# A change to a kernel

A Trainium2 kernel in Tile. Each change is traced through the code before it is run; then its result is given, and at the end why.

## The inputs

From the reference program:

~~~python
D_MODEL = 1024
BATCH = 1
SEQ = 1024
DEPTH = 2
DEC_BATCH = 1
DEC_SEQ = 32
PAST_LEN = 1024
CHUNK = 64
N_MIXERS = 2
N_SSM_LAYERS = (DEPTH + 1) // 2
N_ATTN_LAYERS = DEPTH // 2
SSM_GROUP = 16
SSM_GROUPS = D_MODEL // SSM_GROUP
SSM_STATE = 64
DT_MIN = 1e-3
DT_MAX = 1e-1
N_HEADS = 16
N_KV_HEADS = 4
HEAD_DIM = 64
ATTN_WIDTH = N_HEADS * HEAD_DIM
KV_WIDTH = N_KV_HEADS * HEAD_DIM
IDX_HEADS = 8
IDX_DIM = 64
TOPK_MAX = 256
Q_BLOCK = 128
ROT_DIM = HEAD_DIM // 4
ROPE_THETA = 500000.0
OFF_K = ATTN_WIDTH
OFF_V = OFF_K + KV_WIDTH
OFF_QI = OFF_V + KV_WIDTH
OFF_KI = OFF_QI + IDX_HEADS * IDX_DIM
OFF_WI = OFF_KI + IDX_DIM
IN_COLS = OFF_WI + IDX_HEADS
D_FF = 2816
CONV_W = 3
EPS = 1e-6
NEG = -1e30
kernel_name = "hybrid_s5_dsa_convffn_stream_step"
~~~

The reference program's inputs, by name, type and shape:

~~~text
x_prompt: float32 [1, 1024, 1024]
x_sample: float32 [1, 32, 1024]
state_ssm_re: float32 [1, 1, 64, 64]
state_ssm_im: float32 [1, 1, 64, 64]
cache_k: float32 [1, 1, 1024, 4, 64]
cache_v: float32 [1, 1, 1024, 4, 64]
cache_kidx: float32 [1, 1, 1024, 64]
cache_conv: float32 [2, 1, 2, 2816]
norm_mix: float32 [2, 1024]
norm_ffn: float32 [2, 1024]
ssm_lambda_re: float32 [1, 64, 64]
ssm_lambda_im: float32 [1, 64, 64]
ssm_log_dt: float32 [1, 64]
ssm_b_re: float32 [1, 64, 64, 16]
ssm_b_im: float32 [1, 64, 64, 16]
ssm_c_re: float32 [1, 64, 16, 64]
ssm_c_im: float32 [1, 64, 16, 64]
ssm_d: float32 [1, 1024]
ssm_w_glu: float32 [1, 1024, 2048]
ssm_b_glu: float32 [1, 2048]
attn_w_in: float32 [1, 1024, 2120]
attn_q_norm: float32 [1, 64]
attn_k_norm: float32 [1, 64]
attn_w_o: float32 [1, 1024, 1024]
ffn_w_up: float32 [2, 1024, 5632]
ffn_conv_w: float32 [2, 3, 2816]
ffn_conv_b: float32 [2, 2816]
ffn_w_down: float32 [2, 2816, 1024]
~~~

## The kernel

This version passes the check below. Parts that the changes do not touch are left out, as marked.

~~~python
import math
from contextlib import ExitStack, contextmanager
import numpy as np
import concourse.bass as bass
import concourse.tile as tile
from concourse import mybir
F32 = mybir.dt.float32
F32R = mybir.dt.float32r
I32 = mybir.dt.int32
AF = mybir.ActivationFunctionType
ALU = mybir.AluOpType
AX = mybir.AxisListType
PS = bass.MemoryType.PSUM
P = 128
D = 1024
KD = D // P
# ... lines 17 to 19 left out
BLK = 352
# ... lines 21 to 37 left out
MAGF = 12582912.0
# ... lines 39 to 44 left out
class Trunk:
    def __init__(self, tc, ctx, I, O):
        self.tc, self.nc, self.I, self.O = tc, tc.nc, I, O
        nc = self.nc
        self.const = ctx.enter_context(tc.tile_pool(name="const", bufs=1, reuse_waits="tile"))
        self.xp = ctx.enter_context(tc.tile_pool(name="xp", bufs=1, reuse_waits="tile"))
        self.ident = self.const.tile([P, P], F32, name="ident")
        nc.sync.dma_start(self.ident, I["c_ident"])
        self.ones = self.const.tile([P, 1], F32, name="ones")
        nc.vector.memset(self.ones, 1.0)
# ... lines 55 to 61 left out
        nc, I = self.nc, self.I
# ... lines 63 to 79 left out
    def ps(self, tag="mm"):
        return self.psp.tile([P, 512], F32, tag=tag, name="ps_" + tag, bufs={"mm": 6, "aux": 2, "s": 3, "t": 4, "o": 1}[tag])
    def open_psum(self, ctx):
        self.psp = ctx.enter_context(self.tc.tile_pool(name="psp", bufs=1, space=PS, reuse_waits="tile"))
    def load_vectors(self, pool):
        nc, I = self.nc, self.I
# ... lines 86 to 97 left out
        at = 0
# ... lines 99 to 107 left out
        for t in range(nt):
            n = min(P, total - t * P)
            ps = self.ps("aux")
            nc.tensor.transpose(ps[:, :n], rows[:n, t, :], self.ident[:n, :n])
# ... lines 112 to 115 left out
    def weight(self, view, pool=False):
# ... lines 117 to 122 left out
        if pool:
            nc.gpsimd.tensor_scalar(hi, raw, 1.0, 0.0, op0=ALU.mult, op1=ALU.add)
            nc.gpsimd.tensor_sub(lo, raw, hi.bitcast(F32))
        else:
            nc.scalar.copy(hi, raw)
            nc.vector.tensor_sub(lo, raw, hi.bitcast(F32))
        return hi, lo
    def product(self, ps, terms):
        nc = self.nc
        n = len(terms)
        for i, (wh, wl, xh, xl) in enumerate(terms):
# ... lines 134 to 136 left out
    def rsqrt(self, y, m, tmp, iters=3):
# ... lines 138 to 140 left out
        nc.vector.tensor_scalar(yi, yi, -1.0, float(MAGIC), op0=ALU.mult, op1=ALU.add)
        for _ in range(iters):
            nc.vector.tensor_mul(tmp, y, y)
            nc.vector.scalar_tensor_tensor(tmp, tmp, -0.5, m, op0=ALU.mult, op1=ALU.mult)
            nc.vector.scalar_tensor_tensor(y, tmp, 1.5, y, op0=ALU.add, op1=ALU.mult)
    def norm_block(self, b, gname, g0):
# ... lines 147 to 162 left out
        ps = self.ps("aux")
        for j, o in enumerate(range(0, BLK, P)):
            n = min(P, BLK - o)
            nc.tensor.matmul(ps[:n, j : j + 1], acc[:, o : o + n], self.ones, start=True, stop=True)
# ... lines 167 to 170 left out
        for j, o in enumerate(range(0, BLK, P)):
            n = min(P, BLK - o)
            nc.vector.tensor_scalar(ms[:n, j : j + 1], ps[:n, j : j + 1], 1.0 / D, EPS, op0=ALU.mult, op1=ALU.add)
        self.rsqrt(rs, ms, tm)
        pb = self.ps("aux")
        PX = (1, 3, 5)
        for j, o in enumerate(range(0, BLK, P)):
            n = min(P, BLK - o)
            nc.tensor.matmul(pb[:, o : o + n], rs[:n, j : j + 1].to_broadcast([n, P]), self.ident[:n, :n], start=True, stop=True)
        for k in range(KD):
            xn = self.sm.tile([P, BLK], F32, tag="nxn", name="nxn", bufs=self.nx)
            nc.vector.scalar_tensor_tensor(xn, self.xt[:, k, sl], self.col(gname, g0 + k), pb[:, :BLK], op0=ALU.mult, op1=ALU.mult)
            nc.scalar.copy(self.xh[k][:, sl], xn)
# ... lines 184 to 186 left out
    def load_x(self, raw, m):
        nc = self.nc
        for t0 in range(0, 9, 4):
            ps = self.ps("aux")
            n = min(4, 9 - t0) * P if t0 < 8 else TS
            for t in range(t0, min(t0 + 4, 9)):
                c = P if t < 8 else TS
                nc.tensor.transpose(ps[:, (t - t0) * P : (t - t0) * P + c], raw[:c, t], self.ident[:c, :c])
            nc.any.tensor_copy(self.xt[:, m, t0 * P : t0 * P + n], ps[:, :n])
    def store_block(self, pool, b):
# ... lines 197 to 200 left out
        for o, n in [(o, min(P, e - o)) for o in range(b * BLK, e, P)] + ([(TP, TS)] if b == NB - 1 else []):
            row = pool.tile([P, D], F32, tag="yrow", name="yrow", bufs=2)
            for h in range(2):
                ps = self.ps()
                for k in range(4):
                    nc.tensor.transpose(ps[:n, k * P : (k + 1) * P], self.xt[:, 4 * h + k, o : o + n], self.ident)
                nc.scalar.copy(row[:n, h * 512 : (h + 1) * 512], ps[:n, :])
            nc.sync.dma_start(yp[o : o + n] if o < TP else ys[:n], row[:n])
    def exp(self, pool, dst, x):
# ... lines 210 to 216 left out
        nc.vector.tensor_scalar(k, r, 1.0 / math.log(2.0), MAGF, op0=ALU.mult, op1=ALU.add)
        nc.vector.tensor_scalar_sub(k, k, MAGF)
        l2h = 0.693359375
        nc.vector.scalar_tensor_tensor(r, k, -l2h, r, op0=ALU.mult, op1=ALU.add)
        nc.vector.scalar_tensor_tensor(r, k, l2h - math.log(2.0), r, op0=ALU.mult, op1=ALU.add)
        nc.vector.tensor_scalar_mul(q, r, 1.0 / 5040.0)
        for c in (720.0, 120.0, 24.0, 6.0, 2.0, 1.0):
            nc.vector.scalar_tensor_tensor(q, q, 1.0 / c, r, op0=ALU.add, op1=ALU.mult)
        nc.vector.tensor_scalar_add(ki, k, 127.0)
        nc.vector.tensor_single_scalar(ki, ki, 23, op=ALU.logical_shift_left)
        nc.vector.scalar_tensor_tensor(dst, q, 1.0, ki.bitcast(F32), op0=ALU.add, op1=ALU.mult)
# ... lines 228 to 239 left out
    def ssm_loads(self, tmp):
        nc, I = self.nc, self.I
        G, N = 64, 64
        lam = tmp.tile([G, 2, N], F32, name="lam")
        ldt = tmp.tile([G, 1], F32, name="ldt")
# ... lines 245 to 247 left out
        hin = tmp.tile([G, 2, N], F32, name="hin")
        dsk = tmp.tile([G, 16], F32, name="dsk")
        gn = tmp.tile([G, 16], F32, name="gn")
        bb = tmp.tile([G, 3, N, 16], F32, name="bb")
        cc = tmp.tile([G, 16, 3, N], F32, name="cc")
# ... lines 253 to 259 left out
        for r, nm in enumerate(("re", "im", "re")):
# ... lines 261 to 268 left out
        for r, nm in enumerate(("re", "im", "re")):
            nc.sync.dma_start(cc[:, :, r], I["ssm_c_" + nm][0])
        return dict(lam=lam, ldt=ldt, hin=hin, dsk=dsk, gn=gn, bb=bb, cc=cc, x=x, xs=xs)
    def ssm_params(self, pool, tmp, ld):
        nc, I = self.nc, self.I
        G, N = 64, 64
        small = [G, N]
# ... lines 276 to 281 left out
        dt = tmp.tile([G, 1], F32, name="dt")
# ... lines 283 to 291 left out
        nc.vector.tensor_scalar(k, th, 1.0 / (2 * math.pi), MAGF, op0=ALU.mult, op1=ALU.add)
        nc.vector.tensor_scalar_sub(k, k, MAGF)
# ... lines 294 to 299 left out
        nc.vector.scalar_tensor_tensor(t1, k, -w1, th, op0=ALU.mult, op1=ALU.add)
        nc.vector.scalar_tensor_tensor(t1, k, -w2, t1, op0=ALU.mult, op1=ALU.add)
        nc.vector.scalar_tensor_tensor(r, k, -w3, t1, op0=ALU.mult, op1=ALU.add)
        nc.vector.tensor_sub(rl, t1, r)
        nc.vector.scalar_tensor_tensor(rl, k, -w3, rl, op0=ALU.mult, op1=ALU.add)
# ... lines 305 to 307 left out
        nc.vector.scalar_tensor_tensor(cs, r, -1.0, r, op0=ALU.mult, op1=ALU.max)
        nc.scalar.activation(sn, sn, AF.Sin)
        nc.scalar.activation(cs, cs, AF.Sin, scale=-1.0, bias=halfpi[:G])
        self.exp(tmp, mg, mg)
        pr = tmp.tile([G, 9, N], F32, name="pr")
        pi = tmp.tile([G, 9, N], F32, name="pi")
# ... lines 314 to 320 left out
        fr = tmp.tile([G, 1, N], F32, name="fr")
        fi = tmp.tile([G, 1, N], F32, name="fi")
# ... lines 323 to 331 left out
        nc.vector.tensor_mul(fi[:, 0], pi[:, 1], lre)
        nc.vector.tensor_mul(t2, nre, lim)
        nc.vector.tensor_sub(fi[:, 0], fi[:, 0], t2)
        nc.vector.tensor_mul(fi[:, 0], fi[:, 0], den)
        for n in (1, 2, 4):
            yr = pr[:, n : n + 1].to_broadcast([G, n, N])
            yi = pi[:, n : n + 1].to_broadcast([G, n, N])
            self.cmul(tmp, pr[:, n + 1 : 2 * n + 1], pi[:, n + 1 : 2 * n + 1], pr[:, 1 : n + 1], pi[:, 1 : n + 1], yr, yi)
        tr = tmp.tile([G, 34, 2, N], F32, tag="tr", name="tr")
        t = self.cmul(tmp, None, None, pr[:, 0:8], pi[:, 0:8], fr.to_broadcast([G, 8, N]), fi.to_broadcast([G, 8, N]))
        nc.vector.tensor_sub(tr[:, 0:8, 0], t[0], t[1])
        nc.scalar.copy(tr[:, 0:8, 1], tr[:, 0:8, 0])
        nc.vector.tensor_add(tr[:, 8:16, 1], t[2], t[3])
        nc.scalar.mul(tr[:, 8:16, 0], tr[:, 8:16, 1], -1.0)
        for h in range(2):
            nc.scalar.copy(tr[:, 16:24, h], pr[:, 1:9])
            nc.scalar.mul(tr[:, 24:32, h], pi[:, 1:9], -1.0)
        m8 = tmp.tile(small, F32, name="m8")
        nc.vector.tensor_mul(m8, mg, mg)
        nc.vector.tensor_mul(m8, m8, m8)
        for h in range(2):
            nc.vector.tensor_mul(tr[:, 32, h], m8, m8)
        nc.vector.tensor_copy(tr[:, 33], hin)
        smt = pool.tile([P, 34, G], F32, name="smt")
        slot = lambda s: 7 - s if s < 8 else (23 - s if s < 16 else s)
        for b0 in range(0, 34, 8):
            ps = self.ps()
            n = min(8, 34 - b0)
            for s in range(b0, b0 + n):
                o = slot(s) - b0
                nc.tensor.transpose(ps[:, o * G : (o + 1) * G], tr[:, s].rearrange("g h n -> g (h n)"), self.ident[:G, :G])
            nc.any.tensor_copy(smt[:, b0 : b0 + n], ps[:, : n * G].rearrange("p (s g) -> p s g", g=G))
        ka = float(np.round(4 / math.pi * 2**11) / 2**11)
        kb = 4 / math.pi - ka
        ra = tmp.tile(small, F32R, name="ra")
        rb = tmp.tile(small, F32, name="rb")
        pt = tmp.tile(small, F32, name="pt")
        st = tmp.tile(small, F32, name="st")
        t3 = tmp.tile(small, F32, name="t3")
        nc.vector.tensor_copy(ra, r)
        raf = ra.bitcast(F32)
        nc.vector.tensor_sub(rb, r, raf)
        nc.vector.tensor_scalar_mul(pt, raf, ka)
        nc.vector.tensor_scalar(t3, pt, MAGF, MAGF, op0=ALU.add, op1=ALU.subtract)
        nc.vector.tensor_sub(pt, pt, t3)
        nc.vector.tensor_scalar_mul(st, rl, 4 / math.pi)
        nc.vector.scalar_tensor_tensor(st, rb, 4 / math.pi, st, op0=ALU.mult, op1=ALU.add)
        nc.vector.scalar_tensor_tensor(st, raf, kb, st, op0=ALU.mult, op1=ALU.add)
        wo = tmp.tile([P, 3, 2, N], F32R, name="wo")
        wof = wo.bitcast(F32)
# ... lines 382 to 392 stand in the diff
        for r in range(3):
            nc.gpsimd.tensor_mul(bb[:, r], bb[:, r], gn.rearrange("g (n q) -> g n q", n=1).to_broadcast([G, N, 16]))
        bst, bsw, ca, cb = (pool.tile([P, G, 16], F32, name=n, tag=n) for n in ("bst", "bsw", "ca", "cb"))
        for dst, src, r0, perm, scale in (
            (bst, bb, 0, True, None), (bsw, bb, 1, True, None), (ca, cc, 0, False, sgn), (cb, cc, 1, False, None)):
            for h in range(2):
                ps = self.ps()
                for q in range(8):
                    if perm:
                        v = src.rearrange("g r n q -> g (r n) q")[:, r0 * N : (r0 + 2) * N, 8 * h + q]
                    else:
                        v = src.rearrange("g q r n -> g q (r n)")[:, 8 * h + q, r0 * N : (r0 + 2) * N]
                    nc.tensor.transpose(ps[:, q * G : (q + 1) * G], v, self.ident[:G, :G])
                o = dst[:, :, 8 * h : 8 * h + 8].rearrange("p g q -> p q g")
                i = ps.rearrange("p (q g) -> p q g", g=G)
                if scale is None:
                    nc.scalar.copy(o, i)
                else:
                    nc.scalar.mul(o, i, scale)
        dsg = tmp.tile([G, 16], F32, name="dsg")
        nc.vector.tensor_mul(dsg, dsk, gn)
        ps = self.ps()
        nc.tensor.transpose(ps[:16, :G], dsg, self.ident[:G, :G])
        dg = pool.tile([16, G], F32, name="dg")
        nc.vector.tensor_copy(dg, ps[:16, :G])
        flat = "g a b c -> g (a b c)"
        ld["free"] = bb.rearrange(flat), cc.rearrange(flat), tr.rearrange("g a b c -> g (a b c)")
        return dict(smt=smt, wo=wo, bst=bst, bsw=bsw, ca=ca, cb=cb, dg=dg)
    def _fill(self, pool, name, shape, v):
        t = pool.tile(shape, F32, name=name)
        self.nc.vector.memset(t, v)
        return t
    def ssm_input(self, tmp, ld, uT, wo):
        nc, I = self.nc, self.I
        x, xs = ld["x"], ld["xs"]
        ss = tmp.tile([P, KD, 8], F32, name="ss")
        ms = tmp.tile([P, 9], F32, name="msx")
        rs = tmp.tile([P, 9], F32, name="rsx")
        tm = tmp.tile([P, 9], F32, name="tmx")
        nc.vector.memset(ms[:, 8:9], 1.0)
        n = TS + 16
        junk = tmp.tile([P, 8, P], F32, tag="junk", name="junk", bufs=2)
        nc.scalar.activation(junk[:n].rearrange("p j f -> p (j f)"), xs, AF.Square, accum_out=ms[:n, 8:9])
        for o in range(KD):
            junk = tmp.tile([P, 8, P], F32, tag="junk", name="junk", bufs=2)
            nc.scalar.activation(junk, x[o], AF.Square)
            nc.vector.tensor_reduce(ss[:, o], junk, axis=AX.X, op=ALU.add)
        nc.vector.tensor_reduce(ms[:, 0:8], ss.rearrange("p o j -> p j o"), axis=AX.X, op=ALU.add)
        nc.vector.tensor_scalar(ms, ms, 1.0 / D, EPS, op0=ALU.mult, op1=ALU.add)
        self.rsqrt(rs, ms, tm)
        us = tmp.tile([n, D], F32, name="us")
        nc.vector.tensor_scalar_mul(us, xs, rs[:n, 8:9])
        u, um = [], []
        for o in range(KD):
            t = self.xp.tile([P, 8, 8, 16], F32, tag="xl", name="u", bufs=KD)
            (nc.gpsimd if o % 3 == 2 else nc.vector).tensor_mul(
                t.rearrange("p g j q -> p j g q"), x[o].rearrange("p j (g q) -> p j g q", q=16),
                rs[:, 0:8].rearrange("p (j a b) -> p j a b", a=1, b=1).to_broadcast([P, 8, 8, 16]))
            u.append(t)
        with self.tc.tile_pool(name="usd", bufs=1, space=bass.MemoryType.DRAM) as dp:
            usd = dp.tile([n, D], F32, name="usd")
            nc.sync.dma_start(usd, us)
            um = tmp.tile([96, 4, 8, 16], F32, name="um")
            v = usd.rearrange("(c j) (t g q) -> c t g j q", j=8, t=4, q=16)
            for c in range(6):
                for t in range(4):
                    nc.sync.dma_start(um[16 * c : 16 * c + 16, t], v[c, t])
        ps = self.ps("aux")
        for t in range(4):
            nc.tensor.transpose(ps[:, 96 * t : 96 * t + 96], um[:, t].rearrange("p j q -> p (j q)"), self.ident[:96, :96])
        nc.scalar.copy(uT, ps[:, :384].rearrange("p (t c g) -> p t c g", c=6, g=16))
        ws = []
        for o in range(KD):
            t = self.xp.tile([16, 3, P], F32R, tag="xh", name="wog", bufs=KD)
            for h in range(2):
                nc.gpsimd.dma_start(t[8 * h : 8 * h + 8], wo[64 * h + 8 * o : 64 * h + 8 * o + 8])
            ws.append(t)
        return u, ws
    def ssm(self):
        nc, I, O = self.nc, self.I, self.O
        C = 134
        with ExitStack() as ctx:
# ... lines 475 to 482 stand in the diff
                tz = [pool.tile([P, 8, P], F32, name=f"tz{i}") for i in range(2)]
                m8s = [pool.tile([P, 8, C], F32, name=f"m8{i}") for i in range(2)]
                sel = pool.tile([16, 3, 3 * C], F32R, name="sel")
                sraw = tmp.tile([16, 3, 3 * C], F32, name="sraw")
                nc.scalar.dma_start(sraw, I["c_sel"])
                nc.scalar.copy(sel, sraw)
                uT = pool.tile([P, 4, 6, 16], F32, name="uT")
                for t in tz:
                    nc.gpsimd.memset(t, 0.0)
                for t in m8s:
                    nc.gpsimd.memset(t[:, :, 0:6:5], 0.0)
                par = self.ssm_params(pool, tmp, ld)
                u, wo = self.ssm_input(tmp, ld, uT, par["wo"].rearrange("p v h n -> p v (h n)"))
            smt = par["smt"]
            mq = self._fill(pool, "mq", [P, 1], -0.25)
            sc2 = pool.tile([P, 1], F32, name="sc2")
            bi2 = pool.tile([P, 1], F32, name="bi2")
# ... lines 500 to 505 stand in the diff
            def taps(o):
                gs = slice(8 * o, 8 * o + 8)
                bc = lambda v: v.rearrange("p d (g q) -> p g d q", q=1).to_broadcast([P, 8, 8, 16])
                bg = lambda v: v.rearrange("p g (d q) -> p g d q", d=1).to_broadcast([P, 8, 8, 16])
                ix = wk.tile([P, 8, 8, 16], F32, tag="ix", name="ix", bufs=2)
                tt = wk.tile([P, 8, 8, 16], F32, tag="tt", name="tt", bufs=1)
                nc.gpsimd.tensor_mul(tt, bc(smt[:, 8:16, gs]), bg(par["bsw"][:, gs]))
                nc.vector.tensor_mul(ix, bc(smt[:, 0:8, gs]), bg(par["bst"][:, gs]))
                nc.vector.tensor_add(ix, ix, tt)
                cp = wk.tile([P, 8, 9, 16], F32, tag="cp", name="cp", bufs=2)
                tt = wk.tile([P, 8, 8, 16], F32, tag="tt", name="tt", bufs=1)
                nc.gpsimd.tensor_mul(tt, bc(smt[:, 24:32, gs]), bg(par["cb"][:, gs]))
                nc.scalar.copy(cp[:, :, 0, :], par["ca"][:, gs])
                nc.vector.tensor_mul(cp[:, :, 1:9, :], bc(smt[:, 16:24, gs]), bg(par["ca"][:, gs]))
                nc.vector.tensor_add(cp[:, :, 1:9, :], cp[:, :, 1:9, :], tt)
                cps = wk.tile([P, 8, 8, 16], F32, tag="cps", name="cps", bufs=2)
                nc.sync.dma_start(cps[0:64], cp[64:128, :, 1:9, :])
                nc.sync.dma_start(cps[64:128], cp[0:64, :, 1:9, :])
                m8 = m8s[o % 2]
                for a, b in ((1, 5), (6, C)):
                    nc.gpsimd.tensor_scalar(
                        m8[:, :, a:b], smt[:, 32, gs].rearrange("p (g c) -> p g c", c=1).to_broadcast([P, 8, b - a]), 1.0, 0.0, op0=ALU.mult, op1=ALU.add)
                return dict(ix=ix, cp=cp, cps=cps, m8=m8, tz=tz[o % 2], inm=[])
            def maps(o, d):
                ix, cp = d["ix"], d["cp"]
                gs = slice(8 * o, 8 * o + 8)
                kr = wk.tile([16, 8, P], F32, tag="kr", name="kr", bufs=1)
                dgi = wk.tile([16, 8, 16], F32, tag="dgi", name="dgi", bufs=1)
                nc.gpsimd.tensor_mul(
                    dgi, self.ident[:16, :16].rearrange("p (g q) -> p g q", g=1).to_broadcast([16, 8, 16]),
                    par["dg"][:, gs].rearrange("p (g q) -> p g q", q=1).to_broadcast([16, 8, 16]))
                for h in range(2):
                    ps = self.ps("aux")
                    for g in range(4):
                        nc.tensor.matmul(ps[:16, g * P : (g + 1) * P], ix[:, 4 * h + g, 7], cp[:, 4 * h + g, 0:8, :], start=True, stop=True)
                    nc.scalar.copy(kr[:, 4 * h : 4 * h + 4], ps[:16].rearrange("p (g s) -> p g s", s=P))
                nc.gpsimd.tensor_add(kr[:, :, 0:16], kr[:, :, 0:16], dgi)
                for j in range(8):
                    nc.sync.dma_start(d["tz"][16 * j : 16 * j + 16, :, 16 * j : P], kr[:, :, 0 : P - 16 * j])
                for h in range(2):
                    inm = wk.tile([P, 4, 192], F32, tag="inm", name="inm", bufs=3)
                    ps = self.ps("aux")
                    for g in range(4):
                        nc.tensor.transpose(ps[:, g * P : (g + 1) * P], ix[:, 4 * h + g].rearrange("p d q -> p (d q)"), self.ident)
                    v = ps.rearrange("p (g s) -> p g s", s=P)
                    nc.scalar.copy(inm[:, :, 0:P], v)
                    nc.scalar.copy(inm[:, :, P:192], v[:, :, 0:64])
                    d["inm"].append(inm)
            def angles(o, s):
                g0 = G0[s]
                ng = min(3, 8 - g0)
                W, W2 = ng * C, W3(ng)
# ... lines 558 to 570 stand in the diff
                nc.scalar.activation(cos, v3(pb), AF.Abs)
                nc.scalar.activation(sin, v3(pb), AF.Abs, bias=mq)
                nc.scalar.activation(cos, cos, AF.Sin, scale=-2 * math.pi, bias=self.halfpi)
                nc.scalar.activation(sin, sin, AF.Sin, scale=sc2, bias=bi2)
                pu = self.ps()
                for g in range(ng):
                    nc.tensor.transpose(pu[:, g * P : (g + 1) * P], u[o][:, g0 + g].rearrange("p j q -> p (j q)"), self.ident)
                ut = wk.tile([P, 3, C], F32, tag="ut", name="ut", bufs=3)[:, :ng]
                a = o % 2 * 8 + g0
                nc.gpsimd.tensor_copy(ut[:, :, 0:6], uT[:, o // 2, :, a : a + ng].rearrange("p c g -> p g c"))
                nc.scalar.copy(ut[:, :, 6:], pu[:, : ng * P].rearrange("p (g c) -> p g c", c=P))
                return dict(o=o, s=s, g0=g0, ng=ng, gg=gg, v3=v3, cs=cs, cos=cos, sin=sin, ut=ut)
            def states(d, w):
                g0, ng, ut, v3 = w["g0"], w["ng"], w["ut"], w["v3"]
                p1, p2 = self.ps(), self.ps()
                for g in range(ng):
                    inm = d["inm"][(g0 + g) // 4][:, (g0 + g) % 4]
                    nc.tensor.matmul(p1[:, g * C : (g + 1) * C], inm[:, 0:P], ut[:, g], start=True, stop=True)
                    nc.tensor.matmul(p2[:, g * C : (g + 1) * C], inm[:, 64:192], ut[:, g], start=True, stop=True)
                ga = wk.tile([P, 3, C], F32, tag="ga", name="ga", bufs=2)[:, :ng]
                gb = wk.tile([P, 3, C], F32, tag="gb", name="gb", bufs=1)[:, :ng]
                nc.scalar.copy(ga[:, :, 0], smt[:, 33, w["gg"]])
                gc = ga[:, :, 1:]
                nc.vector.tensor_mul(gc, v3(p1)[:, :, 1:], w["cos"][:, :, 1:])
                nc.vector.tensor_mul(gb[:, :, 1:], v3(p2)[:, :, 1:], w["sin"][:, :, 1:])
                nc.vector.tensor_add(gc, gc, gb[:, :, 1:])
                en = wk.tile([P, 3, C], F32, tag="en", name="en", bufs=2)[:, :ng]
                nc.vector.tensor_tensor_scan(flat(en), flat(d["m8"][:, g0 : g0 + ng]), flat(ga), 0.0, op0=ALU.mult, op1=ALU.add)
                pp = wk.tile([P, 2, 3, C + 1], F32, tag="pp", name="pp", bufs=2)[:, :, :ng]
                pc, pq = pp[:, 0], pp[:, 1]
                nc.gpsimd.memset(pp[:, :, :, 0:1], 0.0)
                nc.vector.tensor_mul(pp[:, :, :, 1:], en.rearrange("p (s g) c -> p s g c", s=1).to_broadcast([P, 2, ng, C]), w["cs"])
                nc.gpsimd.tensor_copy(fcs[:, :, :, w["gg"]].rearrange("p s f g -> p s g f"), pp[:, :, :, 5 : C + 1 : C - 5])
                w["pc"], w["pq"] = pc, pq
            yo = {}
            def outputs(d, w):
                o, g0, ng, ut = w["o"], w["g0"], w["ng"], w["ut"]
                if g0 == 0:
                    yo[o] = wk.tile([P, 8, C], F32, tag="yo", name="yo", bufs=2)
                py = self.ps()
                for g in range(ng):
                    oy = py[:, g * C : (g + 1) * C]
                    nc.tensor.matmul(oy, d["tz"][:, g0 + g], ut[:, g], start=True, stop=False)
                    nc.tensor.matmul(oy, d["cp"][:, g0 + g, 1:9, :].rearrange("p d q -> p (d q)"), w["pc"][:, g, 0:C], start=False, stop=False)
                    nc.tensor.matmul(oy, d["cps"][:, g0 + g].rearrange("p d q -> p (d q)"), w["pq"][:, g, 0:C], start=False, stop=True)
                nc.scalar.copy(yo[o][:, g0 : g0 + ng], w["v3"](py))
            def rows(o):
                last = o == KD - 1
                zo = wk.tile([P, 8, C], F32, tag="cp" if last else "zo", name="zo", bufs=2 if last else 1)
                for i in range(8):
# ... lines 621 to 624 left out
                x = wk.tile([P, T], F32, tag="zt", name="zt", bufs=1)
# ... lines 626 to 628 left out
                nc.scalar.copy(xh, x)
# ... lines 630 to 636 left out
            for i, (o, s) in enumerate(subs):
# ... lines 638 to 645 left out
                if o + 1 < KD:
                    if s == 0:
                        ops[o + 1] = taps(o + 1)
                        if o == KD - 2:
                            first = self.glu_first(pool, wk)
                    if s == 1:
                        maps(o + 1, ops[o + 1])
                    if (o, s) == (1, 2):
                        self.load_vectors(wk)
            outputs(ops[KD - 1], ws[len(subs) - 1])
            ps = self.ps("aux")
            nc.tensor.matmul(ps[:, :P], fcs[:, 0].rearrange("p f g -> p (f g)"), self.ident, start=True, stop=False)
            nc.tensor.matmul(ps[:, :P], fcs[:, 1].rearrange("p f g -> p (f g)"), swap, start=False, stop=True)
            fin = wk.tile([P, P], F32, tag="dgi", name="fin", bufs=1)
            nc.vector.tensor_copy(fin, ps[:, :P])
            for f, nm in enumerate(("sample", "prompt")):
                nc.gpsimd.dma_start(O["ssm_re_" + nm][0, 0], fin[64 * f : 64 * f + 64, 0:64])
                nc.gpsimd.dma_start(O["ssm_im_" + nm][0, 0], fin[64 * f : 64 * f + 64, 64:128])
            rows(KD - 1)
            first()
    def glu_weight(self, new, m, half, e=None):
        nc = self.nc
        w = self.I["ssm_w_glu"][0].rearrange("(k g q) f -> q g k f", g=8, q=16)
        c = half * D + m * P
        raw, hi, lo = (new(i) for i in range(3))
        for k in range(KD):
            (e or nc.sync).dma_start(raw[:, k], w[:, :, k, c : c + P])
        nc.scalar.copy(hi, raw)
        nc.vector.tensor_sub(lo, raw, hi.bitcast(F32))
        return hi, lo
    def glu_first(self, pool, wk):
        nc = self.nc
        rooms = (((wk, "tt", 1), (pool, "bst", 1), (pool, "bsw", 1)), ((wk, "ix", 2), (pool, "ca", 1), (pool, "cb", 1)))
        def new(half):
            def tile(i):
                p, tag, bufs = rooms[half][i]
                return p.tile([P, KD, P], F32R if i else F32, tag=tag, name=f"g{i}", bufs=bufs)
            return tile
        ws = [self.glu_weight(new(half), 0, half, nc.gpsimd if half else None) for half in range(2)]
        def products():
            self.first = [[self.ps()[:, :BLK] for _ in ws] for _ in range(NB)]
            for ks in (range(KD - 1), (KD - 1,)):
                for b in range(NB):
                    for ps, w in zip(self.first[b], ws):
                        self.glu_part(ps, w, b, ks)
        return products
    def glu_part(self, ps, w, b, ks):
        nc = self.nc
        hi, lo = w
        sl = slice(b * BLK, (b + 1) * BLK)
        for k in ks:
            xh, xl = self.xh[k][:, sl], self.xl[k][:, sl]
            nc.tensor.matmul(ps, hi[:, k], xh, start=(k == 0), stop=False)
            nc.tensor.matmul(ps, hi[:, k], xl, start=False, stop=False)
            nc.tensor.matmul(ps, lo[:, k], xh, start=False, stop=(k == KD - 1))
    def glu(self, after_block):
        nc, I = self.nc, self.I
        xp = I["x_prompt"][0].rearrange("(t p) f -> p t f", p=P)
        with self.tc.tile_pool(name="glu", bufs=2, reuse_waits="tile") as gp:
            def weight(m, half):
                def tile(i):
                    n = f"gw{m % 2}" if i else "graw"
                    return gp.tile([P, KD, P], F32R if i else F32, tag=n, name=n, bufs=4 if i else 2)
                return self.glu_weight(tile, m, half, nc.gpsimd if m == 1 and half else None)
            def residual(m):
                raw = gp.tile([P, 9, P], F32, tag="xcol", name="xcol")
                nc.sync.dma_start(raw[:, 0:8], xp[:, :, m * P : (m + 1) * P])
                self.loaded = nc.sync.dma_start(raw[:TS, 8], I["x_sample"][0, :, m * P : (m + 1) * P]).ins
                return raw
            gp.tile([P, KD, P], F32R, tag="gw0", name="gw0", bufs=4)
            gp.tile([P, P - 24], F32, name="pad", bufs=1)
            for m in range(KD):
                if m != 1:
                    ws = [weight(max(m, 1), half) for half in range(2)]
                x = residual(m)
                if m == AHEAD:
                    self.behind.append(self.loaded)
                for b in range(NB):
                    sl = slice(b * BLK, (b + 1) * BLK)
                    if m:
                        pa, pg = sums = [self.ps()[:, :BLK] for _ in ws]
                        for ps, w in zip(sums, ws):
                            self.glu_part(ps, w, b, range(KD))
                    else:
                        pa, pg = self.first[b]
                    if b == 0:
                        self.load_x(x, m)
                    sg = gp.tile([P, BLK], F32, tag="sg", name="sg")
                    nc.scalar.activation(sg, pg, AF.Sigmoid, bias=self.col("b_glu", KD + m))
                    nc.vector.scalar_tensor_tensor(sg, pa, self.col("b_glu", m), sg, op0=ALU.add, op1=ALU.mult)
                    nc.vector.tensor_add(self.xt[:, m, sl], self.xt[:, m, sl], sg)
                    if m == KD - 1:
                        after_block(b)
    def project(self, ps, t, w, kw, a, b):
        o, n = self.toks[t]
        for k in range(KD):
            hi, lo = w[k // kw]
            c = k % kw
            xh, xl = self.xh[k][:, o : o + n], self.xl[k][:, o : o + n]
            self.nc.tensor.matmul(ps, xh, hi[:, c, a:b], start=(k == 0), stop=False)
            self.nc.tensor.matmul(ps, xh, lo[:, c, a:b], start=False, stop=False)
            self.nc.tensor.matmul(ps, xl, hi[:, c, a:b], start=False, stop=(k == KD - 1))
    def open_spares(self):
        rooms = (
            ("nacc0", ("cosk", 144), ("sink", 144), ("gaink", 64)),
            ("nacc1", ("wi", 72), ("ksh", 32), ("ksl", 32), ("rki", 32), ("ki0", 128)),
            ("nsq", ("cosq", 144), ("sinq", 144), ("gainq", 64)),
            ("nsq", ("ssk", 36), ("krs", 36), ("tmk", 36), ("wc0", 1), ("wc1", 1), ("ki1", 128)),
            ("nxn", ("rot", 192), ("fold", 128)),
            ("nxn", ("qs", 256)),
        )
        self.spares, self.turns = {}, {"ki": 0}
        for tag, *parts in rooms:
            t = self.sm.tile([P, BLK], F32, tag=tag, name="room", bufs={"nsq": self.nq, "nxn": self.nx}.get(tag, 1))
            o = 0
            for name, n in parts:
                self.spares[name] = t[:, o : o + n]
                for late, early in (("ssq", "fold"), ("tmq", "wi")):
                    if name == early:
                        self.spares[late] = t[:, o : o + 144]
                o += n
    def spare(self, name, shape):
        v = self.spares[name]
        if len(shape) == 2:
# ... lines 770 to 782 left out
    def split_rows(self, hi, lo, ps):
        nc = self.nc
        nc.scalar.copy(hi, ps)
        nc.vector.tensor_sub(lo, ps, hi.bitcast(F32))
    def stack(self, dst, ps):
        nc = self.nc
        nc.scalar.copy(dst, ps)
        nc.vector.tensor_sub(dst[64:128], ps[64:128], dst[64:128].bitcast(F32))
    def attn_inputs(self, ctx):
        nc, I = self.nc, self.I
# ... lines 793 to 800 left out
        W = I["attn_w_in"][0].rearrange("(k p) f -> p k f", p=P)
# ... lines 802 to 811 left out
        with ExitStack() as pctx:
# ... lines 813 to 816 left out
            for nm, src in (("q", "attn_q_norm"), ("k", "attn_k_norm")):
                g = self.spare("gain" + nm, [64])
                nc.sync.dma_start(g, I[f"attn_{nm}_norm"][0:1].to_broadcast([P, 64]))
                c, s = (self.spare(n + nm, [NT, 16]) for n in ("cos", "sin"))
                row = lambda a, b: g[:, a:b].rearrange("p (t c) -> p t c", t=1).to_broadcast([P, NT, b - a])
# ... lines 822 to 840 left out
    def index_scores(self, ip, W, OQI, OKI, cos, sin, sc):
        nc, I, O = self.nc, self.I, self.O
# ... lines 843 to 850 left out
        tab = lambda v, t, n, h: v[:n, t : t + 1].to_broadcast([n, h, 16])
        def keys(t, ps):
            o, n = self.toks[t]
            ki = self.spare(self.turn("ki"), [2, 64])
            nc.scalar.copy(ki[:n], ps[:n, 0:64].rearrange("p (d c) -> p d c", d=1).to_broadcast([n, 2, 64]))
            nc.scalar.mul(wi[:n, t], ps[:n, 64:72], 8.0**-0.5)
            self.rotary(nc.vector, rki[:n], ki[:n], tab(cos, t, n, 2), tab(sin, t, n, 2))
            nc.sync.dma_start((O["kidx_prompt"][0, 0, o : o + n] if t < 8 else O["kidx_sample"][0, 0]), ki[:n, 0])
            def rest():
                pt = self.ps("aux")
                nc.tensor.transpose(pt[:, :n], ki[:n].rearrange("p d c -> p (d c)"), self.ident[:n, :n])
# ... lines 862 to 866 left out
        def queries(t, ps, h0):
            n = self.toks[t][1]
            qi = ip.tile([P, 4, 2, 64], F32, tag="qi", name="qi", bufs=2)
            nc.scalar.copy(qi[:n], ps[:n, :256].rearrange("p (h d c) -> p h d c", d=1, c=64).to_broadcast([n, 4, 2, 64]))
            self.rotary(nc.vector, rqi[:n], qi[:n].rearrange("p h d c -> p (h d) c"), tab(cos, t, n, 8), tab(sin, t, n, 8))
            def rest():
                pt = self.ps("aux")
                for h in range(4):
                    nc.tensor.transpose(pt[:, h * n : (h + 1) * n], qi[:n, h].rearrange("p d c -> p (d c)"), self.ident[:n, :n])
# ... lines 876 to 888 left out
        def prompt_logits(t, q, h0, hs):
            for h in hs:
                for c0 in range(0, ext[t], 512):
# ... lines 892 to 897 left out
                    else:
                        nc.vector.scalar_tensor_tensor(s, r, g, s, op0=ALU.mult, op1=ALU.add)
        wk = [(0, 3), (3, 6), (6, 8)]
        wa = [self.weight(W[:, a:b, OQI + 256 : OKI + 72]) for a, b in wk]
# ... lines 902 to 916 left out
        sums = []
# ... lines 918 to 931 left out
        def sample_split(j, kr):
            pt = self.ps("aux")
            for i in range(2):
                nc.tensor.transpose(pt[:, i * P : (i + 1) * P], kr[:, i].rearrange("p d c -> p (d c)"), self.ident)
            k2 = ip.tile([P, 2, 264], F32R, tag="raw", name="k2", bufs=RB)
            self.split_rows(k2[:, 0, 0:256], k2[:, 1, 0:256], pt[:, 0:256])
            for i, own in enumerate((ksh, ksl)):
                nc.scalar.copy(k2[:, i, 256:264], own[:, 8 * j : 8 * j + 8])
            return k2
        def sample_sum(j, rs):
# ... lines 942 to 945 left out
            if j == 3:
                s8 = ip.tile([P, 264], F32, tag="r", name="s8", bufs=3)
                nc.scalar.copy(s8, sums[0][:, 0:264])
# ... lines 949 to 966 left out
        for i, (t, h0) in enumerate(todo):
# ... lines 968 to 990 left out
    def select(self, mp, wk, sc):
# ... lines 992 to 999 left out
        junk = [wk.tile([P, T], BF, tag="r", name="junk", bufs=3) for _ in range(3)]
# ... lines 1001 to 1003 left out
        for i, nm in enumerate(("cnt", "need", "thr", "key", "m", "cand", "up", "val", "x")):
# ... lines 1005 to 1007 left out
        for i, t in enumerate(ts):
            nc.vector.memset(d["thr"][:, i : i + 1], 2 * K - ext[t] if i < ns else K)
        def count(x):
            for i, t in enumerate(ts):
# ... lines 1012 to 1015 left out
                else:
                    turn[0] ^= 1
                    nc.vector.tensor_scalar(junk[turn[0]][: rows(t), : ext[t]], v, c, 0.0, op0=ALU.is_ge, op1=ALU.add, accum_out=o)
# ... lines 1019 to 1037 left out
        for i, t in enumerate(ts):
            self.found[t] = dict(sc=sc[t][: rows(t)], sign=i < ns, **{nm: cut(d[nm], i) for nm in ("val", "need", "key", "m", "up")})
    def make_mask(self, t, tile):
# ... lines 1041 to 1050 left out
        def above():
            nc.vector.tensor_scalar(gt, sc, v, 0.0, op0=ALU.is_gt, op1=ALU.add, accum_out=need)
        above()
        if d["sign"]:
            nc.vector.tensor_scalar(d["up"], need, 256.0, 1.0, op0=ALU.is_ge, op1=ALU.mult)
            nc.vector.tensor_tensor(d["key"], d["key"], d["up"], op=ALU.add)
            nc.vector.tensor_tensor(d["val"], d["key"], d["m"], op=ALU.bitwise_xor)
            above()
        nc.vector.tensor_scalar(eq, sc, v, 1.0, op0=ALU.is_equal, op1=ALU.mult)
        nc.vector.tensor_tensor_scan(c, eq, eq, 0.0, op0=ALU.add, op1=ALU.max)
        nc.vector.tensor_scalar(need, need, -1.0, 256.0, op0=ALU.mult, op1=ALU.add)
        nc.vector.scalar_tensor_tensor(eq, c, need, eq, op0=ALU.is_le, op1=ALU.mult)
        nc.gpsimd.tensor_add(eq, gt, eq)
        nc.gpsimd.tensor_scalar(self.mask[t][:n], eq, self.BIG, -self.BIG, op0=ALU.mult, op1=ALU.add)
# ... lines 1065 to 1067 left out
    def pool_split(self, hi, lo, x):
        nc = self.nc
        if HIA:
            nc.scalar.copy(hi, x)
        else:
            nc.gpsimd.tensor_scalar(hi, x, 1.0, 0.0, op0=ALU.mult, op1=ALU.add)
        nc.gpsimd.tensor_sub(lo, x, hi.bitcast(F32))
    def columns(self, wk, ws, a, beside):
        nc = self.nc
        raws = [wk.tile([P, 3, 4, 64], F32, tag="raw", name="raw", bufs=RB) for _ in ws]
        for t in range(a, a + 3):
            n = self.toks[t][1]
            for w, raw in zip(ws, raws):
# ... lines 1081 to 1085 left out
                beside(nc.scalar.copy(dst, ps[:n, :256]).ins)
# ... lines 1087 to 1094 left out
    def heads(self, wk, raw, a, tab, ss, pool=True):
# ... lines 1096 to 1098 left out
        sq = wk.tile([P, 12, 64], F32, tag="kl", name="sq")
# ... lines 1100 to 1108 left out
        if n > 1:
            nc.vector.tensor_reduce(ss[:, 4 * a : 4 * a + 12], sq[:, :, 0:n], axis=AX.X, op=ALU.add)
        else:
            nc.gpsimd.tensor_copy(ss[:, 4 * a : 4 * a + 12], sq[:, :, 0])
        nc.gpsimd.tensor_mul(r3[:, :, 16:64], r3[:, :, 16:64], gain[:, 16:64].rearrange("p (t c) -> p t c", t=1).to_broadcast([P, 12, 48]))
        bc = lambda v: v[:, a : a + 3].rearrange("p t (h c) -> p t h c", h=1).to_broadcast([P, 3, 4, 16])
        self.rotary(nc.gpsimd, self.spare("rot", [3, 4, 16]), raw, bc(cos), bc(sin))
        return r3
    def project_heads(self, wk, jobs, W, tabs, pool, beside=lambda ins: None):
        nc, O = self.nc, self.O
        at = {"k": 1024, "v": 1280}
# ... lines 1120 to 1126 left out
        for a in range(0, 9, 3):
            for j, raw, s in zip(jobs, self.columns(wk, ws, a, beside), ss):
                if j == "v":
                    self.rows_out(nc.scalar, raw, a, ((self.vd[0:TP], self.vd[TP:T]), (rows(O["v_prompt"]), rows(O["v_sample"]))))
                elif j == "k":
                    rs, tm = self.spare("krs", [36]), self.spare("tmk", [36])
                    r3 = self.heads(wk, raw, a, tabs["k"], s, False)
                    s, r = (v[:, 4 * a : 4 * a + 12] for v in (s, rs))
                    nc.vector.tensor_scalar(s, s, 1.0 / 64.0, EPS, op0=ALU.mult, op1=ALU.add)
                    self.rsqrt(r, s, tm[:, 4 * a : 4 * a + 12])
                    nc.gpsimd.tensor_mul(r3, r3, r.rearrange("p (t c) -> p t c", c=1).to_broadcast([P, 12, 64]))
                    self.rows_out(nc.sync, raw, a, ((self.kd[0:TP], self.kd[TP:T]), (rows(O["k_prompt"]), rows(O["k_sample"]))))
                else:
                    self.queries_out(wk, raw, a, tabs["q"], s, j)
# ... lines 1141 to 1144 left out
    def queries_out(self, wk, raw, a, tab, ss, g):
        self.heads(wk, raw, a, tab, ss)
        self.rows_out(self.nc.sync, raw, a, ((self.qd[0:TP, g], self.qd[TP:T, g]),))
    def attend(self, kp, ap):
        nc, I = self.nc, self.I
# ... lines 1150 to 1156 left out
        nc.vector.tensor_copy(identr, self.ident)
        for tag, shape, bufs, dt in (
            ("kh", [P, T], 2, F32R), ("kl", [P, T], 2, F32R), ("vr", [P, 9, 64], 2, F32), ("q", [P, 512], 2, F32R),
            ("kr", [P, 9, 2, 64], 1, F32), ("qr", [P, 4, 64], 2, F32), ("qp", [P, 4, 2, 64], QPB, F32R)):
            kp.tile(shape, dt, tag=tag, name=tag, bufs=bufs)
        late, started = [], []
        def keys(g, sample):
# ... lines 1164 to 1183 left out
            for t0 in range(0, nt, 4):
# ... lines 1185 to 1187 left out
                for t in range(t0, t1):
                    m = min(P, n - t * P)
                    nc.tensor.transpose(ps[:, (t - t0) * P : (t - t0) * P + m], kr[:m, t].rearrange("p d c -> p (d c)"), self.ident[:m, :m])
                self.split_rows(kh[:, t0 * P : t0 * P + e], kl[:, t0 * P : t0 * P + e], ps[:, :e])
            return kh, kl, vr
        def queries(g, i):
# ... lines 1194 to 1202 left out
            nc.scalar.copy(q[:, : 4 * n], ps[:, : 4 * n])
            return q
        def softmax(qs, kh, kl, x, m, scale, sums):
# ... lines 1206 to 1209 left out
            for j, q in enumerate(qs):
                pr = ap.tile([P, T], F32, tag="p", name="p", bufs=PB)
                prs.append(pr)
                for c, (c0, c1) in enumerate(cuts):
# ... lines 1214 to 1216 left out
                    nc.vector.tensor_tensor_reduce(
                        pr[:, c0:c1], ps[:, : c1 - c0], m[:, c0:c1], 1.0, -3.0e38, op0=ALU.add, op1=ALU.max, accum_out=mx[:, j, c : c + 1])
                if j % GR == GR - 1 or j == n - 1:
# ... lines 1220 to 1222 left out
                    nc.vector.scalar_tensor_tensor(mx[:, a:b, 3], mx[:, a:b, 0], -1.0, scale(a, b), op0=ALU.mult, op1=ALU.mult)
# ... lines 1224 to 1227 left out
        def values(prs, vr, outs, x):
# ... lines 1229 to 1237 left out
            for t0 in range(0, nk, per):
# ... lines 1239 to 1241 left out
                for t in ts:
                    m = min(P, x - t * P)
                    for j, pr in enumerate(prs):
                        c = (t - t0) * w + j * P
                        nc.tensor.transpose(ps[:m, c : c + P], pr[:, t * P : t * P + m], self.ident)
# ... lines 1247 to 1251 left out
                else:
                    nc.scalar.copy(pt[:rows, :e], ps[:rows, :e])
# ... lines 1254 to 1258 left out
        def finish(po, n, cols, rsrc):
            u = ap.tile([P, 2, P], F32, tag="ou", name="ou", bufs=2)[:, :, :n]
            if RC:
                r = ap.tile([P, 2, P], F32, tag="ot", name="ot", bufs=2)[:, :, :n]
                nc.scalar.copy(r, rsrc)
# ... lines 1264 to 1266 left out
            for j in range(2):
                hi, lo = self.xh[k0 + j][:, o : o + n], self.xl[k0 + j][:, o : o + n]
                nc.scalar.copy(hi, u[:, j])
# ... lines 1270 to 1275 left out
        for s, (g, i) in enumerate(steps):
# ... lines 1277 to 1295 left out
        def mask_of(s):
            if s < len(steps) and steps[s][1] not in made:
                made.add(steps[s][1])
                self.make_mask(steps[s][1], scratch)
        def scores(s, j):
# ... lines 1301 to 1311 left out
                sums = ap.tile([P, 4], F32, tag="sums", name="sums", bufs=3)
# ... lines 1313 to 1315 left out
            if i < 8:
# ... lines 1317 to 1319 left out
                if j == 1:
                    nc.vector.reciprocal(sums, sums)
                    d["L"] = ap.tile([P, 4, 64], F32, tag="L", name="L", bufs=2)
                    nc.vector.tensor_copy(d["L"], sums.rearrange("p (h c) -> p h c", c=1).to_broadcast([P, 4, 64]))
            else:
# ... lines 1325 to 1327 left out
                nc.vector.tensor_copy(d["L"][:, 0], sums[:, 0:1].to_broadcast([P, 64]))
        def outputs(s, j):
# ... lines 1330 to 1336 left out
            if i < 8:
                values(d[j], vr, [(half(r)[:, j * P : (j + 1) * P], lambda v, r=r: v[:, r * P : (r + 1) * P]) for r in range(2)], ext[i])
                if j == 1:
                    pr = self.ps(XT)
                    for k in range(2):
                        nc.tensor.transpose(pr[:, k * P : (k + 1) * P], L[:, 2 * k : 2 * k + 2].rearrange("p r c -> p (r c)"), self.ident)
                    pj = lambda v: v.rearrange("p (j q) -> p j q", j=2)
                    finish(pj(po[:, 0:256]), P, (2 * g, i * P), pj(pr[:, 0:256]))
            else:
# ... lines 1346 to 1349 left out
                nc.tensor.transpose(px[0:64, 0:P], L[:, 0], self.ident)
                rr = ap.tile([P, 2, TS], F32, tag="rr", name="rr", bufs=1)
                for r in range(2):
                    nc.scalar.copy(rr[64 * r : 64 * r + 64], odd(r)(px[0:64, 0:P]))
# ... lines 1354 to 1356 left out
        for a, u in enumerate(units + [None] * 2):
# ... lines 1358 to 1368 left out
    def out_proj(self, after_block):
        nc, I = self.nc, self.I
        wo = I["attn_w_o"][0].rearrange("(k p) f -> p k f", p=P)
        w = {}
        def one(m, b):
            if m not in w:
                w[m] = self.weight(wo[:, :, m * P : (m + 1) * P])
# ... lines 1376 to 1388 left out
    def ffn(self, layer, after_block, pool=None):
        nc, I = self.nc, self.I
# ... lines 1391 to 1395 left out
        with ExitStack() as ctx:
# ... lines 1397 to 1416 left out
            def conv_in(u, b):
                ps = products(u["wa"], b)
                for co, n, to in cuts[b]:
                    nc.scalar.copy(u["a"][:, co + 2 : co + 2 + n], ps[:, to - b * BLK : to - b * BLK + n])
            def conv(u, c0=0, c1=AW - 2):
                a, c, f = u["a"], u["c"][:, c0:c1], u["f"]
                w = lambda j: self.col("conv_w", (layer * 3 + j) * NF + f)
                nc.vector.tensor_scalar(c, a[:, c0 + 2 : c1 + 2], w(2), self.col("conv_b", layer * NF + f), op0=ALU.mult, op1=ALU.add)
                nc.vector.scalar_tensor_tensor(c, a[:, c0 + 1 : c1 + 1], w(1), c, op0=ALU.mult, op1=ALU.add)
                nc.vector.scalar_tensor_tensor(c, a[:, c0:c1], w(0), c, op0=ALU.mult, op1=ALU.add)
# ... lines 1427 to 1430 left out
            def gate(u, b, bv):
                for co, n, to in cuts[b]:
# ... lines 1433 to 1435 left out
                    nc.scalar.copy(hh, h)
# ... lines 1437 to 1477 left out
            for s in range(4):
                nc.tensor.transpose(ps[:NF, s * P : (s + 1) * P], tails[:, :, s], self.ident)
# ... lines 1480 to 1486 left out
def trunk(tc, I, O):
    with ExitStack() as ctx:
# ... lines 1489 to 1503 left out
                k.attend(kp, c.enter_context(tc.tile_pool(name="at", bufs=1, reuse_waits="tile")))
        with ExitStack() as c:
# ... lines 1506 to 1510 left out
            st = []
            k.ffn(1, lambda b: k.store_block(st[0], b), lambda x: st.append(x.enter_context(tc.tile_pool(name="st", bufs=1, reuse_waits="tile"))))
def host_constants():
    f = np.float32
    ident = np.eye(P, dtype=f)
# ... lines 1516 to 1523 left out
    return {
        "c_cos": lay(np.concatenate([c, c], 1)),
        "c_sin": lay(np.concatenate([-s, s], 1)),
        "c_ident": ident,
        "c_fold": np.tile(np.eye(TS, dtype=f), (4, 4)),
        "c_swap": np.roll(ident, 64, axis=0),
# ... lines 1530 to 1545 left out
def kernel(**inputs):
# ... lines 1547 to 1551 left out
    arrays, I, O = {}, {}, {}
    for name, a in given.items():
        arrays[f"in_{name}_dram"] = a
        I[name] = nc.dram_tensor(f"in_{name}_dram", a.shape, mybir.dt.from_np(a.dtype), kind="ExternalInput").ap()
# ... lines 1556 to 1561 left out
~~~

## The check

Each version is built for the chip and then run in the instruction-level simulator with its race detector on. The run must end, and the outputs must be finite and agree with the reference within bounds. A version can fail by a data race, a semaphore race, a deadlock, NaN or inf, wrong values, a read of memory that it has not written, or a refusal by the build. The simulator fills memory that was never written with NaN and refuses most reads of bytes that still belong to an earlier tile. Tile gives a tile its slot at its first write; tiles of one tag take their slots in the order in which the code first writes them, while other ready work may be reordered; a deadlock over slots is found when the kernel is built.

## Change 1, to the kernel above

~~~diff
--- before.py
+++ after.py
@@ -382,11 +382,11 @@
         two = lambda v: v.rearrange("g (h n) -> g h n", h=1).to_broadcast([G, 2, N])
         nc.vector.tensor_copy(wo[:G, 1], two(pt))
         nc.scalar.mul(wo[G:, 1], two(pt), 0.0)
-        nc.scalar.copy(wo[:G, 0], wof[:G, 1])
+        nc.scalar.mul(wo[:G, 0], wof[:G, 1], -1.0)
         nc.vector.tensor_sub(pt, pt, wof[:G, 1, 0])
         nc.vector.tensor_add(st, st, pt)
         nc.vector.tensor_copy(wo[:G, 2], two(st))
-        nc.vector.tensor_scalar_add(t3, st, -2e-5)
+        nc.vector.tensor_scalar(t3, st, -1.0, 2e-5, op0=ALU.mult, op1=ALU.add)
         nc.scalar.copy(wo[G:, 0], two(t3))
         nc.vector.tensor_sub(st, st, wof[:G, 2, 0])
         nc.scalar.copy(wo[G:, 2], two(st))
@@ -475,8 +475,8 @@
             pool = ctx.enter_context(self.tc.tile_pool(name="ssm", bufs=1, reuse_waits="tile"))
             with self.tc.tile_pool(name="ssmt", bufs=1, reuse_waits="tile") as tmp:
                 ld = self.ssm_loads(tmp)
-                ngi = pool.tile([P, P], F32R, name="ngi")
-                nc.vector.tensor_scalar_mul(ngi, self.ident, -1.0)
+                big = pool.tile([P, P], F32R, name="big")
+                nc.vector.tensor_scalar(big, self.ident, 0.0, MAGF, op0=ALU.mult, op1=ALU.add)
                 swap = pool.tile([P, P], F32, name="swap")
                 nc.sync.dma_start(swap, I["c_swap"])
                 fcs = pool.tile([P, 2, 2, 64], F32, name="fcs")
@@ -500,6 +500,10 @@
             nc.vector.tensor_scalar_mul(sc2, self.sgn, -2 * math.pi)
             nc.vector.tensor_scalar_mul(bi2, self.sgn, math.pi / 2)
             wk = ctx.enter_context(self.tc.tile_pool(name="ssmw", bufs=1, reuse_waits="tile"))
+            ones = wk.tile([64, 3 * C], F32R, tag="kk", name="ones", bufs=1)
+            for i, v in enumerate((1.0, -1.0)):
+                nc.vector.tensor_scalar(
+                    ones[32 * i : 32 * i + 32], self.ident[32 * i : 32 * i + 32, 0:1].to_broadcast([32, 3 * C]), 0.0, v, op0=ALU.mult, op1=ALU.add)
             G0 = (0, 3, 6)
             W3 = lambda ng: ng * C
             flat = lambda v: v.rearrange("p g c -> p (g c)")
@@ -558,13 +562,11 @@
                 v3 = lambda t: t[:, :W].rearrange("p (g c) -> p g c", c=C)
                 gg = slice(8 * o + g0, 8 * o + g0 + ng)
                 w, st = wo[o], sel[:, s, :W2]
-                pa = self.ps()
-                nc.tensor.matmul(pa[:, :W2], w[:, 0], st, start=True, stop=True)
-                kk = wk.tile([P, 3 * C], F32R, tag="kk", name="kk", bufs=1)
-                nc.vector.tensor_scalar(kk[:, :W2], pa[:, :W2], MAGF, MAGF, op0=ALU.add, op1=ALU.subtract)
                 pb = self.ps()
-                nc.tensor.matmul(pb[:, :W2], w[:, 1], st, start=True, stop=False)
-                nc.tensor.matmul(pb[:, :W2], ngi, kk[:, :W2], start=False, stop=False)
+                nc.tensor.matmul(pb[:, :W2], big[0:1], ones[0:1, :W2], start=True, stop=False)
+                nc.tensor.matmul(pb[:, :W2], w[:, 0], st, start=False, stop=False)
+                nc.tensor.matmul(pb[:, :W2], big[32:33], ones[32:33, :W2], start=False, stop=False)
+                nc.tensor.matmul(pb[:, :W2], w[:, 1], st, start=False, stop=False)
                 nc.tensor.matmul(pb[:, :W2], w[:, 2], st, start=False, stop=True)
                 cs = wk.tile([P, 2, 3, C], F32, tag="cs", name="cs", bufs=3)[:, :, :ng]
                 cos, sin = cs[:, 0], cs[:, 1]
~~~

### Trace

1. The diff, hunk by hunk.
- Hunk 1: `wo[:G, 0]` becomes `-wof[:G, 1]` (ScalarE, F32R output); `t3` becomes `-st + 2e-5`, which feeds `wo[G:, 0]`. Shapes unchanged.
- Hunk 2: `ngi` is replaced by `big`, [128,128] F32R in pool `ssm`, every element `ident*0 + MAGF`.
- Hunk 3: new tile `ones`, [64, 402] F32R, tag `kk`, bufs=1, pool `ssmw`; rows 0..31 hold +1, rows 32..63 hold -1.
- Hunk 4: `pa` (an "mm" tile) and the per-call `kk` tile go; `pb` takes five matmuls, with operands at partitions 0 (1 row), 0 (16 rows), 32 (1 row), 0 (16 rows), 0 (16 rows).

2. Sign of slot 0. `wo[:G, 0]` was `wof[:G, 1]`, call it a, the F32R part of `pt`. `wo[G:, 0]` was `st - 2e-5`, with `st` taken after `tensor_add(st, st, pt)`; call it b. The new values are -a and `-st + 2e-5` = -b. Both halves are the exact negatives of the old ones. `ws` copies `wo[64h + 8o : +8]` into rows 8h..8h+7, so `w[:, 0]` is the old operand negated in all 16 rows.

3. Intended arithmetic. Old: A = `w[:, 0]`·`st`; `kk` = (A + MAGF) - MAGF = round(A); `pb` = W1 - round(A) + W2. New, in program order: `pb` = MAGF·1; adding -A gives MAGF - A, rounded to an integer since MAGF = 1.5·2^23 has unit spacing in fp32; adding MAGF·(-1) gives -round(A); then + W1 + W2. Does the result match? It does, provided each matmul adds its finished sum into fp32 PSUM and the five adds land in order. Tie rounding is symmetric in sign because MAGF is even. MAGF has two significant bits, so an F32R store keeps it. How the array orders the partial sums of an F32R matmul the Trainium skill does not say; the old `- 2e-5` bias survives with flipped sign.

4. Writers before readers. `big` is written whole by one VectorE `tensor_scalar` from `self.ident`, loaded by `nc.sync.dma_start(self.ident, I["c_ident"])`; finite times 0.0 plus MAGF is MAGF. For `ones`: trip i=0 writes partitions 0..31 from `ident[0:32, 0:1]` broadcast to 402 columns, value 1.0; trip i=1 writes 32..63, value -1.0. Input and output start on the same quadrant each time, with one SBUF input. The reads are `ones[0:1, :W2]` and `ones[32:33, :W2]`. G0 = (0, 3, 6) gives ng = 3, 3, 2 and W2 = 402, 402, 268, all within the 402 written columns. Every byte read has a writer under its own name.

5. Tag `kk`. `ones` holds the single slot until the last `angles` call, o=7, s=2. The per-call `kk` tile is removed, so no printed line asks for a second tile of that tag; `glu_first` uses `tt`, `bst`, `bsw`, `ix`, `ca`, `cb`. The size is 402·4 = 1608 bytes per partition, as before, and `big` equals `ngi` at 512 bytes. The local name `ones` leaves `self.ones` alone. Space and slots close on equal sizes.

6. Tag "mm". Each `angles` call now takes two tiles (`pb`, `pu`) of the six slots, formerly three. A `pb` is released after the two `Abs` activations read it; those depend only on the five matmuls and `mq`. Fewer tiles are live. The interleaving of `angles`, `states` and `outputs` is in lines 638 to 645, left out. The removed block takes with it the waits TensorE→VectorE on `pa`, VectorE→TensorE on `kk`, and the reuse wait on `kk`; all three guarded tiles that no longer exist.

7. Accumulation flags. The first matmul has `start=True`, stationary `big[0:1]` of [1,128], so it writes 128 partitions and columns 0..W2-1 of one bank; 402 ≤ 512. The other four have `start=False` on the same region and add. `pb` is one [128,512] fp32 tile, a full 2 KiB bank, so no other group clears its bits. The flags are sound.

8. Operand placement. In the third matmul `big[32:33]` and `ones[32:33, :W2]` both start at partition 32. The Trainium skill, "TensorE: Matmul & The Clock Gate", states that the row of the tile position follows the start partition of the SBUF operands, at 0, 32, 64 or 96. Start 32 is therefore legal, both operands agree, both are F32R in SBUF, and the output starts at PSUM partition 0. The consequence is that this matmul runs in row tile (32, 0).

9. Neighbours on TensorE. For o=0, s=0:
- mm1: `big[0:1]`, K=1, row tile 0, 402 columns of `pb`.
- mm2: `w[:, 0]`, K=16, tile `wog` at partition 0, row tile 0.
- mm3: `big[32:33]`, K=1, row tile 32, same columns.
- mm4, mm5: `w[:, 1]`, `w[:, 2]`, K=16, row tile 0.
All K are at most 32, so all five fit 32-row tiles. In the old group `w[:, 1]`, `ngi` (K=128) and `w[:, 2]` all began at row 0 and shared array rows. mm3 is the first write to `pb` whose rows are disjoint from those of both neighbours. The pattern repeats at a middle call (o=3, s=1, 402 columns) and the last (o=7, s=2, 268 columns).

10. Can mm3 overlap mm2 or mm4? The same TensorE page says matmuls start and end in program order, yet those in distinct row groups run concurrently, starting a few nanoseconds apart; a 402-column stream lasts far longer. The Trainium skill, "PSUM — Partial Sum Buffer", states that different row tiles cannot access one bank at the same time, that software must synchronise them, and that such a pair raises the collision error at four or more columns.

11. Does any line order them? mm3 reads `big` and `ones`, both written before the loop, so its semaphore waits are met long before. mm2 waits on `wo[o]` and `sel`; mm4 reads the same tiles. Tile gives two TensorE instructions queue order only, which does not cover different row tiles writing one bank. No other engine touches `pb` between mm2 and mm4, and the printed lines carry no manual dependency there. So mm2 → mm3 and mm3 → mm4 are unsynchronised writes to one bank, on all four quadrants. The ordering assumed in step 3 is not secured by a wait.

12. Remaining places. The `Abs` reads of `v3(pb)` on ScalarE wait on the group through Tile's cross-engine tracking, and cover W = W2 written columns. Hunk 1 keeps the reader and writer sets of `wo`, `t3` and `st`.

13. Weighing. Steps 2 to 8 close: signs, writers, slots, space and operand legality hold. The fault is the third matmul in row tile 32 writing the bank of `pb` beside row-tile-0 matmuls, present on every schedule from the first `angles` call. A builder check that refuses this at build time is possible but not shown by any printed line. Wrong values from the rounding inside PSUM would only be judged at the end of the run. The forecast is a PSUM bank conflict reported as a data race at the first `angles` call.

Verdict before the run: it fails with a data race (chance of passing: 27 in 100).

### Result

The version failed with a data race.

~~~text
PsumBankConflict: PSUM bank conflict (core 0): PE WRITE(ps_mm_630) and the earlier PE WRITE(ps_mm_630) both use PSUM bank 3, partitions 0-31, and nothing orders them: the earlier instruction is PE instruction #105 and engine PE is only synchronized with PE instructions through #99. PSUM collision: two Tensor Engine matmuls from different row tiles (stationary operands at SBUF partitions 0 and 32, tiling mode 32x128) write the same PSUM bank quadrant (partitions 0-127 and 0-127) without ordering. The PE array runs different row tiles of one tiling mode concurrently; on trn2 this is NRT error 1004 (PSUM_COLLISION) at 4 or more fp32 columns per matmul and silently wrong sums at 1-2 columns.
Prior Instruction I-632 :  PE Matmult wait:S[DMASW0_49]>=16 out=[dt.float32@ps_mm_630_set:[[512, 128], [1, 402]]] in=[dt.float32r@sel_124_set:[[1206, 16], [1, 402]], dt.float32r@wog_537_set:[[384, 16], [1, 128]]] start_tensor_calc=False stop_tensor_calc=False tile_size=(32, 128) tile_position=(0, 0) 
Current Instruction I-633 :  PE Matmult wait:S[DVE_49]>=142 out=[dt.float32@ps_mm_630_set:[[512, 128], [1, 402]]] in=[dt.float32r@ones_571_set+12864:[[402, 1], [1, 402]], dt.float32r@big_115_set+4096:[[128, 1], [1, 128]]] start_tensor_calc=False stop_tensor_calc=False tile_size=(32, 128) tile_position=(32, 0) 
~~~

## Trying a fix

Steps 8 to 11 found this fault. I-633 is the third matmul into `ps_mm_630`, with `big[32:33]` and `ones[32:33]` at tile_position (32, 0); I-632 is the `w[:, 0]` matmul at (0, 0). Subtracting MAGF must happen in row tile 0, preferably without more columns.

~~~diff
--- before.py
+++ after.py
@@ -501,8 +501,6 @@
             nc.vector.tensor_scalar_mul(bi2, self.sgn, math.pi / 2)
             wk = ctx.enter_context(self.tc.tile_pool(name="ssmw", bufs=1, reuse_waits="tile"))
-            ones = wk.tile([64, 3 * C], F32R, tag="kk", name="ones", bufs=1)
-            for i, v in enumerate((1.0, -1.0)):
-                nc.vector.tensor_scalar(
-                    ones[32 * i : 32 * i + 32], self.ident[32 * i : 32 * i + 32, 0:1].to_broadcast([32, 3 * C]), 0.0, v, op0=ALU.mult, op1=ALU.add)
+            ones = wk.tile([2, 3 * C], F32R, tag="kk", name="ones", bufs=1)
+            nc.vector.tensor_scalar(ones, self.ident[0:2, 0:1].to_broadcast([2, 3 * C]), 3.0, -2.0, op0=ALU.mult, op1=ALU.add)
             G0 = (0, 3, 6)
             W3 = lambda ng: ng * C
@@ -566,5 +564,5 @@
                 nc.tensor.matmul(pb[:, :W2], big[0:1], ones[0:1, :W2], start=True, stop=False)
                 nc.tensor.matmul(pb[:, :W2], w[:, 0], st, start=False, stop=False)
-                nc.tensor.matmul(pb[:, :W2], big[32:33], ones[32:33, :W2], start=False, stop=False)
+                nc.tensor.matmul(pb[:, :W2], big[0:2], ones[0:2, :W2], start=False, stop=False)
                 nc.tensor.matmul(pb[:, :W2], w[:, 1], st, start=False, stop=False)
                 nc.tensor.matmul(pb[:, :W2], w[:, 2], st, start=False, stop=True)
~~~

`ident[0:2, 0]` is (1, 0), so the rows of `ones` hold 1 and -2. Row 0 alone gives MAGF; both give MAGF - 2·MAGF = -MAGF, exact in fp32. All five matmuls start at partition 0 with K at most 32, hence one row tile and queue order. Column bytes stay the same. The remaining risk is numeric: each product must be summed before it joins PSUM, as the rounding already requires; a small angle error could also show only now. Chance of passing: 86 in 100.

The patched version passed the check.

The run confirms that the third matmul in row tile 0 removes the reported conflict and that the outputs stay within bounds; it was not run on a chip. The patch cures the fault, and the pair of third and fourth matmuls with it. It gives up the overlap between row tiles and makes exactness rest also on 1·MAGF and -2·MAGF being summed before they join PSUM. No other matmul of this group in the printed lines starts off partition 0.

## Why change 1 failed

The deciding rule is in the message and on the PSUM page named in step 10: matmuls of different row tiles of one tiling mode run concurrently and may not write one PSUM bank quadrant without software ordering. Before the change the rounded value was subtracted through `ngi`, which starts at partition 0 and spans 128 rows, so it shared array rows with its neighbours and queue order was enough. A chip would be harmed too: at 402 columns the skill page and the message both give error 1004.

The trace in hindsight. Steps 8 to 11 decided it, and they hold. The message names only the second and third matmuls; the third and fourth, which step 11 also found, go unreported, and the patched version has them in one row tile too. The doubt in step 13 about a build refusal is settled: the version was built and run. The doubt in step 3 about rounding inside PSUM is settled for the simulator only, since the patched version keeps the five-matmul sum and passes. Step 6 rested partly on left-out lines, and said so. One of its sentences is false: the two `Abs` activations do not depend only on the matmuls and `mq`. They write `cos` and `sin` in the `cs` tile, whose tag has three slots, so they also wait for the last use of an earlier `cs` tile. The change leaves that wait as it was, and the failure does not turn on it.

To carry over. When a change adds a matmul whose K is small enough for a row tile of 32 or 64 rows, check the start partition of its SBUF operands against those of the other TensorE writes to the same PSUM bank, in the same accumulation group or not. Writes from different row tiles of one tiling mode to one bank and quadrant can run concurrently, and queue order alone does not protect them.
